# A change to a kernel

A Trainium2 kernel in raw Bass. Each change is traced through the code before it is run; then its result is given, and at the end why.

## The inputs

From the reference program:

~~~python
D_MODEL = 1024
BATCH = 1
SEQ = 256
DEPTH = 2
DEC_BATCH = 8
DEC_SEQ = 4
PAST_LEN = 2048
PAGE_SIZE = 128
HEAD_DIM = 64
ROT_DIM = HEAD_DIM // 4
ROPE_THETA = 500000.0
EPS = 1e-6
Q_BLOCK = 128
H_DSA = 4
D_DSA = H_DSA * HEAD_DIM
H_IDX = 8
D_IDX = 64
TOPK_MAX = 256
DIL_PATTERNS = ((128, 1), (512, 4), (2048, 16))
N_DIL_GROUPS = 3
H_PER_DIL = 2
H_DIL = H_PER_DIL * N_DIL_GROUPS
D_DIL = H_DIL * HEAD_DIM
H_SSD = 6
P_SSD = HEAD_DIM
D_SSD = H_SSD * P_SSD
G_SSD = 2
N_SSD = 128
CONV_W = 4
CONV_DIM = D_SSD + 2 * G_SSD * N_SSD
CHUNK = 128
D_MIX = D_DSA + D_DIL + D_SSD
SPLIT_SIZES = (D_DSA, D_DSA, D_DSA, D_DSA, H_IDX * D_IDX, D_IDX, H_IDX,
               D_DIL, D_DIL, D_DIL, D_DIL, D_SSD, CONV_DIM, H_SSD)
D_PROJ = 4 * D_DSA + H_IDX * D_IDX + D_IDX + H_IDX + 4 * D_DIL + D_SSD + CONV_DIM + H_SSD
kernel_name = 'hybrid_dsa_dilated_ssd_decode_step'
~~~

The reference program's inputs, by name, type and shape:

~~~text
x_prompt: float32 [1, 256, 1024]
x_sample: float32 [8, 4, 1024]
cache_dsa_kv: float32 [2, 160, 128, 2, 4, 64]
cache_dsa_kidx: float32 [2, 160, 128, 64]
cache_dil0: float32 [2, 8, 128, 2, 2, 64]
cache_dil1: float32 [2, 8, 512, 2, 2, 64]
cache_dil2: float32 [2, 8, 2048, 2, 2, 64]
state_conv: float32 [2, 8, 3, 896]
state_ssd: float32 [2, 8, 6, 64, 128]
page_table: int32 [8, 16]
final_norm_w: float32 [1024]
norm_w: float32 [2, 1024]
w_in: float32 [2, 1024, 4430]
w_out: float32 [2, 1024, 1024]
conv_w: float32 [2, 4, 896]
conv_b: float32 [2, 896]
dt_bias: float32 [2, 6]
a_log: float32 [2, 6]
d_skip: float32 [2, 6]
ssd_norm_w: float32 [2, 384]
~~~

## The kernel

This version passes the check below. Parts that the changes do not touch are left out, as marked.

~~~python
from contextlib import ExitStack
import numpy as np
import concourse.bass as bass
from concourse import mybir
F32 = mybir.dt.float32
BF16 = mybir.dt.bfloat16
F16 = mybir.dt.float16
I32 = mybir.dt.int32
ALU = mybir.AluOpType
ACT = mybir.ActivationFunctionType
AX = mybir.AxisListType
P = 128
DEPTH = 2
D_MODEL = 1024
KT = D_MODEL // P
TP = 256
NB, NQ = 8, 4
TS = NB * NQ
T = TP + TS
# ... lines 20 to 32 left out
QI, KI, QA, XBC, KA, ZZ, QC, KC, VC, GC, VA, GA = 0, 4, 5, 7, 14, 16, 19, 22, 25, 28, 31, 33
NTILE = 35
NXBC = 7
NW = NTILE + KT
WSLOTS = 4
# ... lines 38 to 43 left out
ROPED = [QI, QI + 1, QI + 2, QI + 3, KI, QA, QA + 1, KA, KA + 1, QC, QC + 1, QC + 2, KC, KC + 1, KC + 2]
# ... lines 45 to 48 left out
BITS = 31
NCOUNT = BITS + 1
PARTNER = [i + 8 if i < 8 else i - 8 if i < 16 else i for i in range(32)]
# ... lines 52 to 69 left out
NKV, KREC, VREC = 8, 320, 256
# ... lines 71 to 73 left out
RING = ([("page", n) for n in range(KITEMS)] + [("window", n) for n in range(NB)] + [("value", n) for n in range(6)]
        + [(kind, n + (NB if kind == "window" else 6)) for n in range(NB) for kind in ("window", "value")]
        + [("value", n) for n in range(6 + NB, NGRP)])
PLACE = {_item: _at for _at, _item in enumerate(RING)}
def ring_counts():
    used, landed, total, n = [], [], [0] * NKV, 0
    for at, (kind, i) in enumerate(RING):
# ... lines 81 to 96 left out
def bank_plan():
# ... lines 98 to 100 left out
    def proj(i):
        use(f"proj{i}", i if i < 2 else 3 if i == 2 else (i - 1) % 2)
# ... lines 103 to 120 left out
    use("newsegs", 7)
    for n in range(NCOUNT):
        use(f"count{n}", 4)
# ... lines 124 to 131 stand in the diff
        if h % 2 == 0:
            use(f"y{h // 2}", 7)
    for name, bank in (("dk", 6), ("msk0", 2), ("msk1", 3), ("msk2", 5), ("msk3", 4), ("msk4", 7), ("dnt", 7), ("ss0", 3), ("ss1", 5),
# ... lines 135 to 142 left out
    for m in range(KT):
# ... lines 144 to 146 left out
    for name, bank in uses:
        plan[name] = (bank, count[bank])
# ... lines 149 to 160 stand in the diff
for _b, _k in enumerate(bank_plan()[1]):
    PER[f"filled{_b}"] = PER[f"drained{_b}"] = _k
def build(nc, a):
    plan, _ = bank_plan()
    with ExitStack() as ctx:
# ... lines 166 to 172 left out
        fnw = sb("fnw", [P, KT])
        ptab = sb("ptab", [1, NPTAB], I32)
        x = sb("x", [P, KT, T])
        xn = sb("xn", [P, KT, T])
        rstd = sb("rstd", [P, T])
# ... lines 178 to 183 stand in the diff
        wi = sb("wi", [P, 2, 32])
        witok = sb("witok", [P, 2, 8])
# ... lines 186 to 193 left out
        lim = sb("lim", [P, 2])
# ... lines 195 to 222 left out
        ad = sb("ad", [64, T])
        adt = sb("adt", [P, 3, 64])
        nacs = sb("nacs", [P, 3, 6])
        dec = sb("dec", [P, 3, 6])
        xw = sb("xw", [P, 3, 384])
        xwf = xw[:, :, :].rearrange("p t n -> p (t n)")
        sp = xw[0:6, :, 0:T]
        xws = sb("xws", [P, 3, 384])
# ... lines 231 to 233 left out
        ebc = sb("ebc", [P, 6, 10])
        ea = sb("ea", [P, 2, T])
        dsn = ea[0:32, :, :].rearrange("p a t -> p (a t)")[:, 0:384].rearrange("p (g n) -> p g n", g=3)
        pns = ea[0:32, :, :].rearrange("p a t -> p (a t)")[:, 384:512]
        qs = ea[:, 0, 0:256].rearrange("p (b q h) -> p b q h", b=NB, q=NQ)
        cs = sb("cs", [P, 2, 160])
        cbs = sb("cbs", [32, 64])
        lg = cacc[:, :, 0:T]
# ... lines 242 to 248 stand in the diff
        def filled(use):
            return S[f"filled{plan[use][0]}"]
        def drained(use):
            return S[f"drained{plan[use][0]}"]
        def nth(layer, what, n=None):
            if n is None:
                what, n = f"filled{plan[what][0]}", plan[what][1] + 1
            return layer * PER[what] + n
        def before(layer, use):
            return layer * PER[f"filled{plan[use][0]}"] + plan[use][1]
        class Chain:
            def __init__(self, semaphore):
                self.semaphore, self.n = semaphore, 0
            def next(self):
                self.n += 1
                return self.semaphore
        def C(name, lo=0, hi=None, rows=slice(0, P)):
            o, wd = _C[name]
            return const[rows, o + lo:o + (wd if hi is None else hi)]
        def B(name, rows=slice(0, P)):
            o, wd = _B[name]
            return bconst[rows, o:o + wd]
        def prmc(L, name, i=0, rows=slice(0, P)):
            o = PR[name][0] + i
            return prm[rows, L, o:o + 1]
        def ptile(i, lo=0, hi=T, rows=slice(0, P)):
            return pt[rows, slot_of(i), lo:hi]
        def half(h2):
            return slice(64 * h2, 64 * h2 + 64)
        def each(ap, m):
            return ap.unsqueeze(2).to_broadcast([ap.shape[0], ap.shape[1], m])
        def mid(ap, n):
            return ap.unsqueeze(1).to_broadcast([ap.shape[0], n, ap.shape[1]])
        def ident(n):
            return C("ident", 0, n, slice(0, n))
        rows_of = lambda tt: 128 if tt < 2 else TS
        toks_of = lambda tt: (tt * P, tt * P + rows_of(tt))
        def mix(k):
# ... lines 287 to 292 stand in the diff
            if layer or at >= NKV:
                what, n = USED[at - NKV]
                l = layer if at >= NKV else layer - 1
                engine.wait_ge(S[what] if n else filled(what), nth(l, what, n))
            s = at % NKV
            what, item = RING[at]
# ... lines 299 to 309 left out
        def after(engine, kind, layer, item):
            at = PLACE[item] + NKV
            layer, at = (layer, at) if at < len(RING) else (layer + 1, at - len(RING))
# ... lines 313 to 316 left out
        def _(sync):
# ... lines 318 to 335 left out
            for L in range(DEPTH):
# ... lines 337 to 362 left out
                for m in range(KT):
                    next_w(NTILE + m)
            for n in range(2):
                sync.wait_ge(S["y_normed"], 4 * n + 4)
                sync.dma_start(a["y"][:, 4 * n:4 * n + 4, :], xn[:, 4 * n:4 * n + 4, :]).then_inc(S["y_out"], 16)
            sync.wait_ge(S["y_out"], 32)
# ... lines 369 to 374 stand in the diff
                load_item(pool, POOL, 0, item)
            for L in range(DEPTH):
# ... lines 377 to 393 left out
                def masked(b):
                    if b >= 2:
# ... lines 396 to 413 stand in the diff
                    for h2 in range(2):
                        q = ptile(QC + g, TP, T, half(h2)).rearrange("p (b q) -> p b q", q=NQ)
                        place = qcz[half(h2), :].rearrange("p (g b q n) -> p g b q n", g=3, b=NB, n=32)[:, g, :, :, QCZ0 + h2]
                        pool.tensor_copy(place, q).then_inc(S["qcz_ready"], 1)
                for g in range(3):
# ... lines 419 to 426 stand in the diff
                masked(2)
                masked(3)
                consumed(*RING[40:44])
# ... lines 430 to 447 left out
        def _(act):
# ... lines 449 to 463 left out
            for L in range(DEPTH):
                chain = Chain(S["act_chain"])
                def evac(i):
# ... lines 467 to 567 left out
                def token_states(tt):
                    r = slice(0, rows_of(tt))
                    act.wait_ge(filled(f"bt{tt}"), nth(L, f"bt{tt}"))
                    act.activation(btok[r, tt, :], bank_of(f"bt{tt}")[r, 0:256], ACT.Copy).then_inc(drained(f"bt{tt}"), 1)
                evac(16)
                token_states(0)
# ... lines 574 to 602 stand in the diff
                act.wait_ge(filled("y2"), nth(L, "y2"))
                for t in range(3):
                    act.wait_ge(S["y_ready"], nth(L, "y_ready", t + 1))
                    act.activation(xwf[:, t * T:(t + 1) * T], ptile(ZZ + t), ACT.Square).then_inc(S["ysq"], 1)
                act.wait_ge(S["sexp_in"], nth(L, "sexp_in", 1))
                act.activation(srow[:, :], srow[:, :], ACT.Exp, bias=st4[:, 1:2], accum_out=st4[:, 2:3]).then_inc(S["sexp"], 1)
# ... lines 609 to 657 left out
                act.sem_clear(S["act_chain"])
        @block.tensor
        def _(pe):
            pe.wait_ge(S["ones_set"], 1)
            def mm(out, lhsT, rhs, start=True, stop=True, **k):
                return pe.matmul(out, lhsT, rhs, start=start, stop=stop, skip_group_check=True, **k)
# ... lines 664 to 672 left out
            for L in range(DEPTH):
                def bit_count(n):
                    pe.wait_ge(drained(f"count{n}"), before(L, f"count{n}"))
                    out = bank_of(f"count{n}")
                    pe.wait_ge(S["cnt_ready"], nth(L, "cnt_ready", n + 1))
                    mm(out[:, 0:1], seg[:, 0, :], cnt[:, 0:1]).then_inc(filled(f"count{n}"), 1)
                def weights(i):
# ... lines 680 to 703 stand in the diff
                    c, g, p = chunk_of(u)
                    for n in (2 * u, 2 * u + 1):
# ... lines 706 to 747 left out
                def windows(item, out, columns, start, stop):
                    b = item % NB
                    at = PLACE["window", item]
# ... lines 751 to 758 left out
                def window_keys(b):
                    if b == 0:
                        pe.wait_ge(S["qcz_ready"], nth(L, "qcz_ready", 6))
                        pe.wait_ge(drained("dk"), before(L, "dk"))
                    ins = windows(b, bank_of("dk"), qcz, True, True)
                    if b < NB - 1:
                        ins.then_inc(S["kv_used"], 1)
                    else:
                        ins.then_inc(filled("dk"), 1)
# ... lines 768 to 779 left out
                def token_rows(name, tt, first, n):
                    lo, hi = toks_of(tt)
# ... lines 782 to 850 left out
                def value_group(grp):
                    at = PLACE["value", grp]
# ... lines 853 to 856 left out
                    for r, (b, j) in enumerate(pages_of(KITEMS + grp)):
                        rows = slice(32 * (b // 2), 32 * (b // 2) + 32)
# ... lines 859 to 902 left out
                pe.wait_ge(drained("newsegs"), before(L, "newsegs"))
                out = bank_of("newsegs")
# ... lines 905 to 911 stand in the diff
                for tt in range(3):
# ... lines 913 to 926 stand in the diff
                    for hp in range(2):
# ... lines 928 to 971 stand in the diff
                    for c in range(2):
# ... lines 973 to 978 stand in the diff
                    if h % 2 == 0:
                        ins.then_inc(S["yh_used"], 1)
                    else:
                        ins.then_inc(filled(f"y{h // 2}"), 1)
                    if h + 2 < 6:
                        bc(h + 2)
                def state_sum(b):
                    pe.wait_ge(S["xwb_ready"], nth(L, "xwb_ready", b + 1))
                    pe.wait_ge(drained(f"ss{b}"), before(L, f"ss{b}"))
                    out = bank_of(f"ss{b}")
# ... lines 989 to 1011 stand in the diff
                    pe.wait_ge(drained(f"msk{c}"), before(L, f"msk{c}"))
                    mm(bank_of(f"msk{c}")[:, :], B("expand", rows), maskbf[rows, 0:512]).then_inc(filled(f"msk{c}"), 1)
# ... lines 1014 to 1022 stand in the diff
                for g in range(3):
                    ins = mm(bank_of("dnt")[:, g * 32:(g + 1) * 32], qcbd[:, g, :, :].rearrange("p q n -> p (q n)"),
                             ptile(KC + g, TP, T))
# ... lines 1026 to 1113 left out
                def output(m, ks):
                    if ks[0] == 5:
                        wt = weights(NTILE + m)
                        pe.wait_ge(drained(f"out{m}"), before(L, f"out{m}"))
                    else:
                        wt = w[:, (L * NW + NTILE + m) % WSLOTS, :, :]
# ... lines 1120 to 1150 left out
        def _(dve):
# ... lines 1152 to 1163 left out
            for L in range(DEPTH):
                chain = Chain(S["dve_chain"])
                tt_, ts_, stt = dve.tensor_tensor, dve.tensor_scalar, dve.scalar_tensor_tensor
                def scaled_evac(i):
                    dve.wait_ge(filled(f"proj{i}"), nth(L, f"proj{i}"))
                    tt_(ptile(i), bank_of(f"proj{i}")[:, 0:T], rstd[:, :], ALU.mult).then_inc(drained(f"proj{i}"), 1)
                def rope(n):
# ... lines 1171 to 1182 stand in the diff
                        dve.tensor_copy(ptile(i, rows=half(1)), ptile(i, rows=half(0))).then_inc(S["roped"], 1)
# ... lines 1184 to 1189 stand in the diff
                    dve.tensor_copy(tails[:, n, 0:3], cin[:, n % 2, TP:TP + 3]).then_inc(chain.next(), 1)
                    dve.tensor_copy(tails[:, n, 3:].rearrange("p (b j) -> p b j", j=3),
                                       cin[:, n % 2, 3 + TP:].rearrange("p (b j) -> p b j", j=7)[:, :, 4:7]).then_inc(chain.next(), 1)
                    ts_(o, cin[:, n % 2, 0:COUT], prmc(L, "cw", 4 * n), prmc(L, "cb", n), ALU.mult, ALU.add).then_inc(chain.next(), 1)
# ... lines 1194 to 1254 left out
                def new_scores():
                    dve.wait_ge(filled("knt"), nth(L, "knt"))
                    stt(out=xn4[:, :], in0=bank_of("knt")[:, 0:32], scalar=QSCALE, in1=C("dsel"),
                        op0=ALU.mult, op1=ALU.mult).then_inc(drained("knt"), 1)
                    dve.wait_ge(drained("knt"), nth(L, "knt"))
                    dve.tensor_reduce(srow[:, NPG * P:], xn4[:, :].rearrange("p (b k) -> p k b", b=NB), AX.X, ALU.add).then_inc(chain.next(), 1)
                    dve.wait_ge(S["dve_chain"], chain.n)
# ... lines 1262 to 1399 left out
                tt_(sc[96:128, 512:516], bank_of("newsegs")[96:128, 0:4], C("newmask", rows=slice(96, 128)), ALU.add).then_inc(drained("newsegs"), 1)
# ... lines 1401 to 1403 left out
                def decay_columns():
                    dve.wait_ge(filled("ad"), nth(L, "ad"))
# ... lines 1406 to 1411 stand in the diff
                    ts_(nacs[0:32, 2, :], adt[0:32, 2, 0:6], -1.0, None, ALU.mult).then_inc(chain.next(), 1)
                    dve.wait_ge(S["dve_chain"], chain.n)
                def weighted_inputs(*tiles):
                    for tt in tiles:
                        r = slice(0, rows_of(tt))
                        dve.wait_ge(filled(f"xs{tt}"), nth(L, f"xs{tt}"))
                        src = bank_of(f"xs{tt}")
                        tt_(xw[r, tt, :].rearrange("p (h n) -> p h n", h=6), src[r, 0:384].rearrange("p (h n) -> p h n", h=6),
                               each(adt[r, tt, 32:38], 64), ALU.mult).then_inc(drained(f"xs{tt}"), 1)
# ... lines 1421 to 1439 stand in the diff
                            dve.wait_ge(S["yh_used"], nth(L, "yh_used", h // 2))
                        else:
                            dve.wait_ge(filled(f"y{(h - 2) // 2}"), nth(L, f"y{(h - 2) // 2}"))
                    dve.wait_ge(filled(f"bc{h}"), nth(L, f"bc{h}"))
                    src = bank_of(f"bc{h}")
                    tt_(lg[:, h % 2, 0:TP].rearrange("p (c i) -> p c i", c=2), src[:, 0:TP].rearrange("p (c i) -> p c i", c=2),
                           mid(C("trij"), 2), ALU.add).then_inc(chain.next(), 1)
                    tt_(lg[0:32, h % 2, TP:T], src[0:32, TP:T], C("trijs", rows=slice(0, 32)), ALU.add).then_inc(S["lin"], 1)
                def g_mul(h):
                    g = h // 3
                    cb = bank_of("cb")
# ... lines 1451 to 1476 stand in the diff
                             each(ebc[:, :, 2 + b], 64), ALU.mult).then_inc(chain.next(), 1)
                    dve.wait_ge(S["dve_chain"], chain.n)
                    tt_(state[:, b, :], state[:, b, :], bank_of(f"ss{b}")[:, 0:384], ALU.add).then_inc(drained(f"ss{b}"), 1)
                def prompt_state_out():
                    tt_(h1.rearrange("p (h n) -> p h n", h=6), h1.rearrange("p (h n) -> p h n", h=6),
# ... lines 1482 to 1516 left out
                def window_probs():
                    dve.wait_ge(S["sdexp"], nth(L, "sdexp", 1))
                    for g in range(3):
                        tt_(dx[:, g, :].rearrange("p (b k) -> p b k", b=NB), mid(drow[:, g, P:], NB),
# ... lines 1521 to 1623 stand in the diff
                dve.wait_ge(S["dve_chain"], chain.n)
                tt_(lim[:, 1:2], lim[:, 0:1], src[:, 1:2], ALU.subtract).then_inc(drained("ties"), 1)
                dve.wait_ge(drained("ties"), nth(L, "ties"))
                stt(out=eqs[:, :], in0=cum, scalar=lim[:, 1:2], in1=eqs[:, :], op0=ALU.is_le, op1=ALU.mult).then_inc(chain.next(), 1)
                dve.wait_ge(S["dve_chain"], chain.n)
# ... lines 1629 to 1635 stand in the diff
                    dve.wait_ge(drained(f"ks{c}"), nth(L, f"ks{c}"))
                    tt_(srow[:, c * 512:(c + 1) * 512], srow[:, c * 512:(c + 1) * 512], src[:, :], ALU.add).then_inc(drained(f"msk{c}"), 1)
                dve.wait_ge(filled("msk4"), nth(L, "msk4"))
                src = bank_of("msk4")
                tt_(srow[:, NPG * P:], srow[:, NPG * P:], src[:, 0:4], ALU.add).then_inc(drained("msk4"), 1)
# ... lines 1641 to 1698 left out
                for hp in range(2):
                    for h2 in range(2):
                        rows = half(h2)
# ... lines 1702 to 1711 left out
                dve.sem_clear(S["dve_chain"])
# ... lines 1713 to 1717 left out
def constants():
# ... lines 1719 to 1728 left out
    cos, sin = np.ones((P, T)), np.zeros((P, T))
# ... lines 1730 to 1736 left out
    put("lastp", np.tile((i == P - 1)[:, None], (1, P)))
    put("trij", past.T)
    s = np.arange(TS)
    same = s[:, None] // NQ == s[None, :] // NQ
# ... lines 1741 to 1856 left out
~~~

## The check

Each version is built for the chip and then run in the instruction-level simulator with its race detector on. The run must end, and the outputs must be finite and agree with the reference within bounds. A version can fail by a data race, a semaphore race, a deadlock, NaN or inf, wrong values, a read of memory that it has not written, or a refusal by the build. The simulator fills memory that was never written with NaN and refuses most reads of bytes that still belong to an earlier tile. The race detector takes semaphore waits and drains, with what follows from them, as order. Queue order serves between TensorE's matmuls and transposes, except in the row-tile case below; on another engine it does not order a compute instruction's write after an earlier compute instruction's read, whatever the distance. It also counts as data races, when nothing orders them, two engines on one PSUM bank and 32-partition quadrant, reads included; two matmuls from different row tiles of one tiling mode into one bank and quadrant; and two Pool instructions in which different Q7 cores both read or both write the same 16 partitions, the cores being counted from each operand's start partition. A wait on an engine's compute instruction covers its earlier compute instructions. Most reads of SBUF or PSUM bytes last written under another tensor's name are refused, padding included.

## Change 1, to the kernel above

~~~diff
--- before.py
+++ after.py
@@ -124,8 +124,8 @@
     use("ties", 4)
     for i in range(16, NTILE):
         proj(i)
-    for name, bank in (("ad", 7), ("xs0", 5), ("bt0", 3), ("bt1", 2), ("xs2", 6), ("xs1", 7), ("bt2", 3), ("knt", 6), ("cb", 2),
-                       ("lastj", 6), ("cbs", 6), ("st0", 5), ("st1", 3)):
+    for name, bank in (("ad", 7), ("xs0", 5), ("bt0", 3), ("bt1", 2), ("xs2", 6), ("xs1", 7), ("bt2", 3), ("cb", 2),
+                       ("lastj", 6), ("cbs", 6), ("knt", 6), ("st0", 5), ("st1", 3)):
         use(name, bank)
     for h in range(6):
         use(f"bc{h}", (3, 5)[h % 2])
@@ -149,12 +149,12 @@
         count[bank] += 1
     return plan, count
 PER = {
-    "rstd_ready": 1, "sq_ready": 8, "sq_used": 7, "y_normed": 8, "xw_ready": 8, "xn_free": 7, "xn_ready": 8, "roped": 15, "ssum_ready": 1, "root_ready": 1,
+    "rstd_ready": 1, "sq_ready": 8, "sq_used": 7, "y_normed": 8, "xw_ready": 8, "xn_free": 7, "xn_ready": 8, "roped": 15, "shuffled": 7, "ssum_ready": 1, "root_ready": 1,
     "qs_ready": 1, "relu_used": 1, "prelu_used": 8, "cnt_ready": NCOUNT + 1, "cin_used": 7, "tanhed": 7, "conved": 7,
     "qz_ready": 1, "qcz_zero": 1, "so_sel": 1, "qcz_ready": 6, "qcbd_ready": 6, "mask_ready": 1, "sexp_in": 1, "sexp": 1, "px_ready": 1,
     "pexp_in": 2, "pexp": 2, "pprob": 2, "pv0_done": 1, "dexp_in": 2, "dexp": 2, "dprob": 2,
     "sdexp_in": 1, "sdexp": 1, "sdprob": 1, "sd_inv": 1, "ysq_done": 1, "dt_in": 1, "dt_e": 1, "ad_ready": 1, "adt_ready": 1,
-    "dec_ready": 1, "xws_ready": 1, "ea_ready": 6, "lin": 6, "lexp": 6, "g_ready": 6, "yh_used": 3, "dn_used": 1,
+    "dec_ready": 1, "xws_ready": 2, "ebc_ready": 6, "lin": 6, "lexp": 6, "g_ready": 17, "yh_used": 3, "dn_used": 1,
     "y_ready": 3, "ysq": 3, "mix_b": 1, "xwb_ready": 8, "kv_used": KV_USED,
     "feat_out": 64, "ki_out": 16, "state_in": 16, "tail_out": 16, "h_out": 32, "copied": 16 * 24,
 }
@@ -178,6 +178,7 @@
         w = sb("w", [P, WSLOTS, KT, P])
         pt = sb("pt", [P, PSLOTS, T])
         tmp = sb("tmp", [P, T])
+        partner = (tmp, rstd)
         misc = sb("misc", [64, T])
         vtok = sb("vtok", [P, 3, 640])
         kv = sb("kv", [P, NKV, 4 * KREC])
@@ -242,7 +243,7 @@
         cum = ea[:, :, :].rearrange("p a t -> p (a t)")[:, 0:SEG]
         bank = [ctx.enter_context(nc.psum_tensor(f"bank{i}", [P, 512], F32)) for i in range(8)]
         S = {name: ctx.enter_context(nc.semaphore(name))
-             for name in ("x_in0", "x_in1", "ptab_in", "prm_in", "cst_in", "const_in", "ones_set", "zeroed", "act_chain", "dve_chain", "y_out",
+             for name in ("x_in0", "x_in1", "ptab_in", "prm_in", "cst_in", "const_in", "ones_set", "zeroed", "act_chain", "dve_chain", "pool_chain", "y_out",
                           *[f"w_in{n}" for n in range(WSLOTS)], *[f"kv_in{n}" for n in range(NKV)], *PER)}
         def bank_of(use):
             return bank[plan[use][0]]
@@ -287,6 +288,8 @@
             return ptile(GA + k) if k < 2 else ptile(GC + k - 2) if k < 5 else ptile(ZZ + k - 5)
         def w_count(layer, i):
             return 16 * ((layer * NW + i) // WSLOTS + 1)
+        def g_count(h):
+            return min(3 * h + 3, PER["g_ready"])
         def landed(layer, at):
             return layer * LANDED_ALL[at % NKV] + LANDED[at]
         def load_item(engine, kind, layer, at):
@@ -369,6 +372,7 @@
         @block.gpsimd
         def _(pool):
             POOL = mybir.EngineType.Pool
+            chain = Chain(S["pool_chain"])
             pool.wait_ge(S["ptab_in"], 16)
             for i, item in enumerate((1, 3, 5, 7)):
                 pool.wait_ge(filled(f"proj{i}"), nth(0, f"proj{i}"))
@@ -396,18 +400,42 @@
                         pool.wait_ge(filled(f"ss{b - 2}"), nth(L, f"ss{b - 2}"))
                     pool.tensor_scalar(xwb[:, b % 2, :], xws[0:32, 2, :], C("bm", b, b + 1, slice(0, 32)), None,
                                        ALU.mult).then_inc(S["xwb_ready"], 1)
+                def rope(n):
+                    i, s = ROPED[n], partner[n % 2][:, :]
+                    pool.wait_ge(S["shuffled"], nth(L, "shuffled", n - 7))
+                    pool.tensor_tensor(s, s, C("sin"), ALU.mult).then_inc(chain.next(), 1)
+                    pool.tensor_tensor(ptile(i), ptile(i), C("cos"), ALU.mult).then_inc(chain.next(), 1)
+                    pool.wait_ge(S["pool_chain"], chain.n)
+                    pool.tensor_tensor(ptile(i), ptile(i), s, ALU.add).then_inc(S["roped"], 1)
+                def state_inputs():
+                    for tt in range(3):
+                        pool.wait_ge(drained(f"xs{tt}"), nth(L, f"xs{tt}"))
+                    pool.wait_ge(S["dec_ready"], nth(L, "dec_ready", 1))
+                    for tt in range(3):
+                        r = slice(0, rows_of(tt))
+                        pool.tensor_tensor(xws[r, tt, :].rearrange("p (h n) -> p h n", h=6), xw[r, tt, :].rearrange("p (h n) -> p h n", h=6),
+                                           each(dec[r, tt, :], 64), ALU.mult).then_inc(S["xws_ready"] if tt else chain.next(), 1)
+                def y_gated(t):
+                    pool.wait_ge(drained(f"y{t}"), nth(L, f"y{t}"))
+                    pool.wait_ge(drained(f"proj{ZZ + t}"), nth(L, f"proj{ZZ + t}"))
+                    pool.tensor_tensor(ptile(ZZ + t), ptile(XBC + t), ptile(ZZ + t), ALU.mult).then_inc(S["y_ready"], 1)
+                rope(8)
                 keep(0, "proj16")
                 pool.wait_ge(S["roped"], nth(L, "roped", 9))
                 feat(KI, KI + 1, 0, "ki_out")
                 feat(KA, KA + 2, 1)
                 keep(1, "proj17")
+                state_inputs()
                 keep(2, "proj18")
-                pool.wait_ge(S["xws_ready"], nth(L, "xws_ready", 1))
+                pool.wait_ge(S["xws_ready"], nth(L, "xws_ready", 2))
                 masked(0)
                 masked(1)
                 keep(3, "proj19")
+                rope(9)
                 keep(4, "proj20")
+                rope(10)
                 keep(5, "proj21")
+                rope(11)
                 pool.wait_ge(S["roped"], nth(L, "roped", 12))
                 pool.wait_ge(S["qcz_zero"], nth(L, "qcz_zero", 1))
                 for g in range(3):
@@ -419,8 +447,16 @@
                     for h2 in range(2):
                         q = ptile(QC + g, TP, T, half(h2)).rearrange("p (b q) -> p b q", q=NQ)
                         pool.tensor_copy(qcbd[half(h2), g, :, h2:2 * NB:2], q.rearrange("p b q -> p q b")).then_inc(S["qcbd_ready"], 1)
+                pool.wait_ge(S["qcz_ready"], nth(L, "qcz_ready", 6))
+                pool.wait_ge(S["qcbd_ready"], nth(L, "qcbd_ready", 6))
+                rope(12)
                 keep(6, "proj23")
+                y_gated(0)
+                rope(13)
                 keep(7, "proj24")
+                rope(14)
+                y_gated(1)
+                y_gated(2)
                 consumed(*RING[32:40])
                 pool.wait_ge(S["roped"], nth(L, "roped", 15))
                 feat(KC, KC + 3, 5)
@@ -574,29 +610,33 @@
                 token_states(1)
                 evac(17)
                 token_states(2)
-                evac(18)
                 act.wait_ge(S["adt_ready"], nth(L, "adt_ready", 1))
+                act.wait_ge(drained("lastj"), nth(L, "lastj"))
                 act.activation(dec[:, 0:2, :], dec[:, 0:2, :], ACT.Exp).then_inc(chain.next(), 1)
                 act.activation(dec[0:32, 2, :], dec[0:32, 2, :], ACT.Exp).then_inc(S["dec_ready"], 1)
+                evac(18)
                 evac(19)
                 act.wait_ge(filled("cbs"), nth(L, "cbs"))
                 act.activation(cbs[:, :], bank_of("cbs")[0:32, 0:64], ACT.Copy).then_inc(drained("cbs"), 1)
+                evac(20)
                 act.wait_ge(filled("st0"), nth(L, "st0"))
                 act.wait_ge(filled("st1"), nth(L, "st1"))
                 act.activation(h1, bank_of("st0")[:, 0:384], ACT.Copy).then_inc(drained("st0"), 1)
                 act.activation(hfin, bank_of("st1")[:, 0:384], ACT.Copy).then_inc(drained("st1"), 1)
-                evac(20)
                 def ssd_exp(h):
                     act.wait_ge(filled(f"bc{h}"), nth(L, f"bc{h}"))
                     src = bank_of(f"bc{h}")
                     if h >= 2:
-                        act.wait_ge(S["g_ready"], nth(L, "g_ready", h - 1))
+                        act.wait_ge(S["g_ready"], nth(L, "g_ready", g_count(h - 2)))
                     act.wait_ge(S["lin"], nth(L, "lin", h + 1))
-                    act.activation(ea[:, h % 2, :], src[:, 0:T], ACT.Exp).then_inc(S["ea_ready"], 1)
+                    act.activation(ea[:, h % 2, :], src[:, 0:T], ACT.Exp).then_inc(drained(f"bc{h}"), 1)
                     for c in range(2):
                         act.activation(lg[:, h % 2, c * P:(c + 1) * P], lg[:, h % 2, c * P:(c + 1) * P], ACT.Exp,
                                           bias=nacs[:, c, h:h + 1]).then_inc(chain.next(), 1)
                     act.activation(lg[0:32, h % 2, TP:T], lg[0:32, h % 2, TP:T], ACT.Exp, bias=nacs[0:32, 2, h:h + 1]).then_inc(S["lexp"], 1)
+                    act.wait_ge(drained(f"bc{h}"), nth(L, f"bc{h}"))
+                    act.activation(ebc[:, h, 0:2], ea[:, h % 2, 127:256:128], ACT.Copy).then_inc(chain.next(), 1)
+                    act.activation(ebc[:, h, 2:10], ea[:, h % 2, TP + NQ - 1:T:NQ], ACT.Copy).then_inc(S["ebc_ready"], 1)
                 for h in range(6):
                     ssd_exp(h)
                     evac(21 + h)
@@ -680,24 +720,21 @@
                     slot = (L * NW + i) % WSLOTS
                     pe.wait_ge(S[f"w_in{slot}"], w_count(L, i))
                     return w[:, slot, :, :]
-                def proj(i, *counts):
-                    at = {len(counts): (3, 7)[:len(counts)], 3: (2, 5, 7)}[len(counts)]
-                    wt = weights(i)
-                    pe.wait_ge(drained(f"proj{i}"), before(L, f"proj{i}"))
-                    out = bank_of(f"proj{i}")
-                    for k in range(KT):
+                def proj(i, lo=0, hi=KT):
+                    wt = w[:, (L * NW + i) % WSLOTS, :, :]
+                    if lo == 0:
+                        weights(i)
+                        pe.wait_ge(drained(f"proj{i}"), before(L, f"proj{i}"))
+                    for k in range(lo, hi):
                         if i == 0:
                             pe.wait_ge(S["xw_ready"], nth(L, "xw_ready", k + 1))
                         if i == LATE_ROOT:
                             pe.wait_ge(S["xn_ready"], nth(L, "xn_ready", k + 1))
-                        ins = mm(out[:, 0:T], wt[:, k, :], xn[:, k, :], start=(k == 0), stop=(k == KT - 1))
+                        ins = mm(bank_of(f"proj{i}")[:, 0:T], wt[:, k, :], xn[:, k, :], start=(k == 0), stop=(k == KT - 1))
                         if i == LATE_ROOT - 1 and k < KT - 1:
                             ins.then_inc(S["xn_free"], 1)
-                        if k in at and k < KT - 1:
-                            bit_count(counts[at.index(k)])
-                    ins.then_inc(filled(f"proj{i}"), 1)
-                    if KT - 1 in at:
-                        bit_count(counts[-1])
+                    if hi == KT:
+                        ins.then_inc(filled(f"proj{i}"), 1)
                 def turn(out, in_, n):
                     return pe.transpose(out, in_, ident(n))
                 def page_pair(u):
@@ -905,7 +942,9 @@
                 for g in range(2):
                     ins = mm(out[96:128, 0:4], wi[:, g, :], relun[:, 4 * g:4 * g + 4], start=(g == 0), stop=(g == 1))
                 ins.then_inc(filled("newsegs"), 1)
-                proj(16, 0, 1, 2)
+                proj(16, 0, 5)
+                bit_count(0)
+                proj(16, 5)
                 pe.wait_ge(S["ad_ready"], nth(L, "ad_ready", 1))
                 pe.wait_ge(drained("ad"), before(L, "ad"))
                 out = bank_of("ad")
@@ -913,14 +952,52 @@
                     lo, hi = toks_of(tt)
                     ins = turn(out[0:hi - lo, tt * 64:(tt + 1) * 64], ad[:, lo:hi], 64)
                 ins.then_inc(filled("ad"), 1)
+                bit_count(1)
                 pe.wait_ge(S["conved"], nth(L, "conved", 7))
                 token_rows("xs", 0, XBC, 3)
                 token_rows("bt", 0, XBC + 3, 2)
                 token_rows("bt", 1, XBC + 3, 2)
                 token_rows("xs", 2, XBC, 3)
-                proj(17, 3, 4, 5)
+                proj(17, 0, 1)
+                bit_count(2)
+                proj(17, 1, 6)
+                bit_count(3)
+                proj(17, 6)
                 token_rows("xs", 1, XBC, 3)
                 token_rows("bt", 2, XBC + 3, 2)
+                bit_count(4)
+                pe.wait_ge(drained("cb"), before(L, "cb"))
+                out = bank_of("cb")
+                for g in range(2):
+                    for c in range(2):
+                        ins = mm(out[:, g * 256 + c * P:g * 256 + (c + 1) * P], ptile(XBC + 3 + g, c * P, (c + 1) * P),
+                                 ptile(XBC + 5 + g, c * P, (c + 1) * P))
+                ins.then_inc(filled("cb"), 1)
+                pe.wait_ge(drained("ad"), nth(L, "ad"))
+                pe.wait_ge(drained("lastj"), before(L, "lastj"))
+                out = bank_of("lastj")
+                for c in range(2):
+                    mm(out[:, 6 * c:6 * c + 6], C("lastp"), adt[:, c, 0:6])
+                mm(out[0:32, 12:18], C("last", rows=slice(0, 32)), adt[0:32, 2, 0:6]).then_inc(filled("lastj"), 1)
+                bit_count(5)
+                proj(18, 0, 4)
+                bit_count(6)
+                proj(18, 4)
+                bit_count(7)
+                proj(19, 0, 4)
+                bit_count(8)
+                proj(19, 4)
+                bit_count(9)
+                pe.wait_ge(drained("cbs"), before(L, "cbs"))
+                out = bank_of("cbs")
+                for g in range(2):
+                    ins = mm(out[0:32, g * 32:g * 32 + 32], ptile(XBC + 3 + g, TP, T), ptile(XBC + 5 + g, TP, T))
+                ins.then_inc(filled("cbs"), 1)
+                proj(20, 0, 3)
+                bit_count(10)
+                proj(20, 3, 7)
+                bit_count(11)
+                proj(20, 7)
                 pe.wait_ge(S["roped"], nth(L, "roped", 9))
                 pe.wait_ge(drained("knt"), before(L, "knt"))
                 for b in range(NB):
@@ -928,44 +1005,28 @@
                         ins = mm(bank_of("knt")[32 * (b // 2):32 * (b // 2) + 32, 0:32], qz[:, hp, b, :], ptile(KA + hp, TP, T),
                                  start=(b % 2 == 0 and hp == 0), stop=(b % 2 == 1 and hp == 1))
                 ins.then_inc(filled("knt"), 1)
-                pe.wait_ge(drained("cb"), before(L, "cb"))
-                out = bank_of("cb")
-                for g in range(2):
-                    for c in range(2):
-                        ins = mm(out[:, g * 256 + c * P:g * 256 + (c + 1) * P], ptile(XBC + 3 + g, c * P, (c + 1) * P),
-                                 ptile(XBC + 5 + g, c * P, (c + 1) * P))
-                ins.then_inc(filled("cb"), 1)
-                proj(18, 6, 7, 8)
-                pe.wait_ge(drained("ad"), nth(L, "ad"))
-                pe.wait_ge(drained("lastj"), before(L, "lastj"))
-                out = bank_of("lastj")
-                for c in range(2):
-                    mm(out[:, 6 * c:6 * c + 6], C("lastp"), adt[:, c, 0:6])
-                mm(out[0:32, 12:18], C("last", rows=slice(0, 32)), adt[0:32, 2, 0:6]).then_inc(filled("lastj"), 1)
-                proj(19, 9, 10, 11)
-                pe.wait_ge(drained("cbs"), before(L, "cbs"))
-                out = bank_of("cbs")
-                for g in range(2):
-                    ins = mm(out[0:32, g * 32:g * 32 + 32], ptile(XBC + 3 + g, TP, T), ptile(XBC + 5 + g, TP, T))
-                ins.then_inc(filled("cbs"), 1)
-                pe.wait_ge(S["xws_ready"], nth(L, "xws_ready", 1))
-                pe.wait_ge(drained("bt2"), nth(L, "bt2"))
-                for c in range(2):
+                def prompt_states(c):
+                    pe.wait_ge(drained(f"bt{c}"), nth(L, f"bt{c}"))
+                    pe.wait_ge(S["xws_ready"], nth(L, "xws_ready", 1))
                     pe.wait_ge(drained(f"st{c}"), before(L, f"st{c}"))
                     out = bank_of(f"st{c}")
                     for g in range(2):
                         ins = mm(out[:, g * 192:(g + 1) * 192], btok[:, c, g * P:(g + 1) * P], xws[:, c, g * 192:(g + 1) * 192])
                     ins.then_inc(filled(f"st{c}"), 1)
-                proj(20, 12, 13, 14)
+                prompt_states(0)
+                bit_count(12)
+                prompt_states(1)
                 def bc(h):
                     pe.wait_ge(drained(f"bc{h}"), before(L, f"bc{h}"))
                     mm(bank_of(f"bc{h}")[:, 0:T], C("ident", h, h + 1, slice(0, 6)).to_broadcast([6, P]), ad[0:6, :]).then_inc(filled(f"bc{h}"), 1)
-                def head(h):
+                def head(h, n):
                     r, hs = half(h % 2), slice(h * 64, h * 64 + 64)
-                    pe.wait_ge(S["g_ready"], nth(L, "g_ready", h + 1))
+                    pe.wait_ge(S["g_ready"], nth(L, "g_ready", g_count(h)))
                     if h == 0:
                         pe.wait_ge(drained("st0"), nth(L, "st0"))
                         pe.wait_ge(S["state_in"], nth(L, "state_in", 16))
+                    if h == 5:
+                        pe.wait_ge(drained("cb"), nth(L, "cb"))
                     if h % 2 == 0:
                         pe.wait_ge(drained(f"y{h // 2}"), before(L, f"y{h // 2}"))
                     y = bank_of(f"y{h // 2}")
@@ -973,6 +1034,7 @@
                         mm(y[r, c * P:(c + 1) * P], xw[:, c, hs], lg[:, h % 2, c * P:(c + 1) * P], start=(c == 0))
                     mm(y[r, TP:T], xw[0:32, 2, hs], lg[0:32, h % 2, TP:T], start=False)
                     mm(y[r, P:TP], h1[:, hs], cs[:, h % 2, 0:P], start=False)
+                    bit_count(n)
                     for b in range(NB):
                         ins = mm(y[r, TP + NQ * b:TP + NQ * b + NQ], state[:, b, hs],
                                  cs[:, h % 2, P + NQ * b:P + NQ * b + NQ], start=False)
@@ -989,23 +1051,43 @@
                     for g in range(2):
                         ins = mm(out[:, g * 192:(g + 1) * 192], btok[0:32, 2, g * P:(g + 1) * P], xwb[:, b % 2, g * 192:(g + 1) * 192])
                     ins.then_inc(filled(f"ss{b}"), 1)
-                bc(0)
-                bc(1)
                 def value_groups(lo, hi):
                     for grp in range(lo, hi):
                         value_group(grp)
-                for h in range(6):
-                    proj(21 + h, *range(15 + 3 * h, min(18 + 3 * h, BITS + 1)))
-                    head(h)
+                bc(0)
+                bit_count(13)
+                bc(1)
+                proj(21, 0, 3)
+                bit_count(14)
+                proj(21, 3)
+                head(0, 15)
+                for h in range(1, 5):
+                    if h < 4:
+                        bit_count(13 + 3 * h)
+                    else:
+                        bit_count(25)
+                    proj(21 + h, 0, 5)
+                    bit_count(14 + 3 * h)
+                    proj(21 + h, 5)
+                    head(h, 15 + 3 * h)
+                proj(26, 0, 2)
+                bit_count(28)
+                proj(26, 2, 6)
+                bit_count(29)
+                proj(26, 6)
+                head(5, 30)
                 window_keys(0)
-                window_keys(1)
+                bit_count(31)
+                for b in range(1, 6):
+                    window_keys(b)
                 pe.wait_ge(drained("ties"), before(L, "ties"))
                 out = bank_of("ties")
                 pe.wait_ge(S["cnt_ready"], nth(L, "cnt_ready", NCOUNT + 1))
                 mm(out[:, 0:1], seg[:, 0, :], cnt[:, 0:1])
                 mm(out[:, 1:2], seg[:, 1, :], cnt[:, 1:2]).then_inc(filled("ties"), 1)
-                for b in range(2, 6):
-                    window_keys(b)
+                window_keys(6)
+                window_keys(7)
+                proj(27, 0, 2)
                 pe.wait_ge(S["mask_ready"], nth(L, "mask_ready", 1))
                 for c in range(4):
                     rows = slice(32 * c, 32 * c + 32)
@@ -1014,9 +1096,7 @@
                 rows = slice(96, 128)
                 pe.wait_ge(drained("msk4"), before(L, "msk4"))
                 mm(bank_of("msk4")[:, 0:4], B("expand", rows), maskbf[rows, 512:516]).then_inc(filled("msk4"), 1)
-                window_keys(6)
-                window_keys(7)
-                proj(27)
+                proj(27, 2)
                 pe.wait_ge(S["qcbd_ready"], nth(L, "qcbd_ready", 6))
                 pe.wait_ge(S["roped"], nth(L, "roped", 15))
                 pe.wait_ge(drained("dnt"), before(L, "dnt"))
@@ -1171,12 +1251,13 @@
                     i = ROPED[n]
                     rows = half(0) if i == KI else slice(0, P)
                     dve.wait_ge(drained(f"proj{i}"), nth(L, f"proj{i}"))
-                    dve.stream_shuffle(tmp[rows, :], ptile(i, rows=rows), PARTNER).then_inc(chain.next(), 1)
-                    dve.wait_ge(S["dve_chain"], chain.n)
-                    tt_(tmp[rows, :], tmp[rows, :], C("sin", rows=rows), ALU.mult).then_inc(chain.next(), 1)
+                    s = tmp[rows, :]
+                    dve.stream_shuffle(s, ptile(i, rows=rows), PARTNER).then_inc(chain.next(), 1)
+                    dve.wait_ge(S["dve_chain"], chain.n)
+                    tt_(s, s, C("sin", rows=rows), ALU.mult).then_inc(chain.next(), 1)
                     tt_(ptile(i, rows=rows), ptile(i, rows=rows), C("cos", rows=rows), ALU.mult).then_inc(chain.next(), 1)
                     dve.wait_ge(S["dve_chain"], chain.n)
-                    ins = tt_(ptile(i, rows=rows), ptile(i, rows=rows), tmp[rows, :], ALU.add)
+                    ins = tt_(ptile(i, rows=rows), ptile(i, rows=rows), s, ALU.add)
                     if i == KI:
                         ins.then_inc(chain.next(), 1)
                         dve.wait_ge(S["dve_chain"], chain.n)
@@ -1184,6 +1265,12 @@
                     else:
                         ins.then_inc(S["roped"], 1)
                     dve.wait_ge(S["roped"], nth(L, "roped", n + 1))
+                def shuffle(n):
+                    i = ROPED[n]
+                    dve.wait_ge(drained(f"proj{i}"), nth(L, f"proj{i}"))
+                    if n >= 10:
+                        dve.wait_ge(S["roped"], nth(L, "roped", n - 1))
+                    dve.stream_shuffle(partner[n % 2][:, :], ptile(i), PARTNER).then_inc(S["shuffled"], 1)
                 def conv(n):
                     dve.wait_ge(drained(f"proj{XBC + n}"), nth(L, f"proj{XBC + n}"))
                     o = cacc[:, n % 2, 0:COUT]
@@ -1406,6 +1493,7 @@
                     src = bank_of("ad")
                     dve.tensor_copy(adt[:, 0:2, :], src[:, 0:128].rearrange("p (t n) -> p t n", t=2)).then_inc(chain.next(), 1)
                     dve.tensor_copy(adt[0:32, 2, :], src[0:32, 128:192]).then_inc(drained("ad"), 1)
+                def decay_signs():
                     dve.wait_ge(S["dve_chain"], chain.n)
                     dve.wait_ge(drained("ad"), nth(L, "ad"))
                     ts_(nacs[:, 0:2, :], adt[:, 0:2, 0:6], -1.0, None, ALU.mult).then_inc(chain.next(), 1)
@@ -1421,19 +1509,8 @@
                 def decays():
                     dve.wait_ge(filled("lastj"), nth(L, "lastj"))
                     src = bank_of("lastj")
-                    tt_(dec[:, 0:2, :], src[:, 0:12].rearrange("p (t n) -> p t n", t=2), nacs[:, 0:2, :], ALU.add).then_inc(chain.next(), 1)
+                    tt_(dec[:, 0:2, :], src[:, 0:12].rearrange("p (t n) -> p t n", t=2), nacs[:, 0:2, :], ALU.add).then_inc(S["adt_ready"], 1)
                     tt_(dec[0:32, 2, :], src[0:32, 12:18], nacs[0:32, 2, :], ALU.add).then_inc(drained("lastj"), 1)
-                    dve.wait_ge(S["dve_chain"], chain.n)
-                    dve.wait_ge(drained("lastj"), nth(L, "lastj"))
-                    dve.memset(lim[:, 0:1], 0.0).then_inc(S["adt_ready"], 1)
-                def state_inputs():
-                    dve.wait_ge(drained("xs1"), nth(L, "xs1"))
-                    dve.wait_ge(drained("xs2"), nth(L, "xs2"))
-                    dve.wait_ge(S["dec_ready"], nth(L, "dec_ready", 1))
-                    for tt in range(3):
-                        r = slice(0, rows_of(tt))
-                        tt_(xws[r, tt, :].rearrange("p (h n) -> p h n", h=6), xw[r, tt, :].rearrange("p (h n) -> p h n", h=6),
-                               each(dec[r, tt, :], 64), ALU.mult).then_inc(S["xws_ready"] if tt == 2 else chain.next(), 1)
                 def lin(h):
                     if h >= 2:
                         if h % 2 == 0:
@@ -1451,26 +1528,16 @@
                     if h == 0:
                         dve.wait_ge(filled("cb"), nth(L, "cb"))
                         dve.wait_ge(drained("cbs"), nth(L, "cbs"))
-                    dve.wait_ge(S["ea_ready"], nth(L, "ea_ready", h + 1))
-                    dve.tensor_copy(ebc[:, h, 0:2], ea[:, h % 2, 127:256:128]).then_inc(chain.next(), 1)
-                    dve.tensor_copy(ebc[:, h, 2:10], ea[:, h % 2, TP + NQ - 1:T:NQ]).then_inc(drained(f"bc{h}"), 1)
-                    tt_(cs[:, h % 2, :], ea[:, h % 2, P:T], ptile(XBC + 5 + g, P, T), ALU.mult).then_inc(chain.next(), 1)
+                    dve.wait_ge(drained(f"bc{h}"), nth(L, f"bc{h}"))
+                    tt_(cs[:, h % 2, :], ea[:, h % 2, P:T], ptile(XBC + 5 + g, P, T), ALU.mult).then_inc(S["g_ready"], 1)
                     dve.wait_ge(S["lexp"], nth(L, "lexp", h + 1))
-                    tt_(lg[:, h % 2, 0:TP], lg[:, h % 2, 0:TP], cb[:, g * 256:(g + 1) * 256], ALU.mult).then_inc(drained("cb") if h == 5 else chain.next(), 1)
-                    tt_(lg[0:32, h % 2, TP:T], lg[0:32, h % 2, TP:T], cbs[:, g * 32:g * 32 + 32], ALU.mult).then_inc(chain.next(), 1)
-                    dve.wait_ge(S["dve_chain"], chain.n)
-                    if h == 5:
-                        dve.wait_ge(drained("cb"), nth(L, "cb"))
-                    dve.memset(lim[:, 0:1], 0.0).then_inc(S["g_ready"], 1)
+                    tt_(lg[:, h % 2, 0:TP], lg[:, h % 2, 0:TP], cb[:, g * 256:(g + 1) * 256], ALU.mult).then_inc(drained("cb") if h == 5 else S["g_ready"], 1)
+                    tt_(lg[0:32, h % 2, TP:T], lg[0:32, h % 2, TP:T], cbs[:, g * 32:g * 32 + 32], ALU.mult).then_inc(S["g_ready"], 1)
                 def y_out(t):
                     dve.wait_ge(filled(f"y{t}"), nth(L, f"y{t}"))
                     src = bank_of(f"y{t}")
                     stt(out=ptile(XBC + t), in0=ptile(XBC + t), scalar=prmc(L, "ds", t), in1=src[:, 0:T],
                              op0=ALU.mult, op1=ALU.add).then_inc(drained(f"y{t}"), 1)
-                    dve.wait_ge(drained(f"y{t}"), nth(L, f"y{t}"))
-                    dve.wait_ge(drained(f"proj{ZZ + t}"), nth(L, f"proj{ZZ + t}"))
-                    tt_(ptile(ZZ + t), ptile(XBC + t), ptile(ZZ + t), ALU.mult).then_inc(S["y_ready"], 1)
-                    dve.wait_ge(S["y_ready"], nth(L, "y_ready", t + 1))
                 def state_out(b):
                     dve.wait_ge(filled(f"ss{b}"), nth(L, f"ss{b}"))
                     tt_(state[:, b, :].rearrange("p (h n) -> p h n", h=6), state[:, b, :].rearrange("p (h n) -> p h n", h=6),
@@ -1521,103 +1588,106 @@
                                bsel.rearrange("p (b k) -> p b k", b=NB), ALU.mult).then_inc(S["sdprob"] if g == 2 else chain.next(), 1)
                     dve.reciprocal(st4b[:, 3:4], st4b[:, 2:3]).then_inc(S["sd_inv"], 1)
                 compare(0)
+                shuffle(8)
                 settle(0)
                 compare(1)
-                rope(8)
+                decay_columns()
                 settle(1)
                 compare(2)
+                decay_signs()
+                weighted_inputs(0)
                 settle(2)
                 compare(3)
-                decay_columns()
+                weighted_inputs(2)
                 settle(3)
                 compare(4)
-                weighted_inputs(0, 2)
+                weighted_inputs(1)
                 settle(4)
                 compare(5)
+                decays()
                 settle(5)
                 compare(6)
-                weighted_inputs(1)
-                new_scores()
                 settle(6)
                 compare(7)
                 settle(7)
                 compare(8)
                 settle(8)
                 compare(9)
-                decays()
                 settle(9)
                 compare(10)
-                state_inputs()
+                shuffle(9)
                 settle(10)
                 compare(11)
                 settle(11)
                 compare(12)
-                rope(9)
+                shuffle(10)
+                new_scores()
                 settle(12)
                 compare(13)
+                lin(0)
                 settle(13)
                 compare(14)
+                lin(1)
+                g_mul(0)
                 settle(14)
                 compare(15)
-                lin(0)
+                shuffle(11)
                 settle(15)
                 compare(16)
-                g_mul(0)
-                lin(1)
+                g_mul(1)
                 settle(16)
                 compare(17)
-                rope(10)
+                lin(2)
                 settle(17)
                 compare(18)
+                shuffle(12)
                 settle(18)
                 compare(19)
-                g_mul(1)
-                lin(2)
+                g_mul(2)
                 settle(19)
                 compare(20)
-                rope(11)
+                y_out(0)
+                lin(3)
                 settle(20)
                 compare(21)
-                y_out(0)
+                shuffle(13)
                 settle(21)
                 compare(22)
-                g_mul(2)
-                lin(3)
+                g_mul(3)
                 settle(22)
                 compare(23)
+                lin(4)
                 settle(23)
                 compare(24)
-                rope(12)
+                shuffle(14)
                 settle(24)
                 compare(25)
-                g_mul(3)
-                lin(4)
+                g_mul(4)
                 settle(25)
                 compare(26)
+                y_out(1)
+                lin(5)
                 settle(26)
                 compare(27)
-                y_out(1)
                 settle(27)
                 compare(28)
-                g_mul(4)
-                lin(5)
+                g_mul(5)
                 settle(28)
                 compare(29)
                 settle(29)
                 compare(30)
-                rope(13)
                 settle(30)
                 compare(31)
-                g_mul(5)
+                y_out(2)
                 settle(31)
                 bound = tb[:, BITS % 2:BITS % 2 + 1].bitcast(F32)
                 ts_(hit[:, :], sc[:, :], bound, 0.0, ALU.is_gt, ALU.add, accum_out=cnt[:, 0:1]).then_inc(chain.next(), 1)
                 ts_(eqs[:, :], sc[:, :], bound, None, ALU.is_equal).then_inc(chain.next(), 1)
                 dve.wait_ge(S["dve_chain"], chain.n)
+                dve.wait_ge(S["ebc_ready"], nth(L, "ebc_ready", 6))
                 dve.tensor_tensor_scan(cum, eqs[:, :], eqs[:, :], 0.0, ALU.add, ALU.max).then_inc(chain.next(), 1)
                 dve.wait_ge(S["dve_chain"], chain.n)
                 dve.tensor_copy(cnt[:, 1:2], cum[:, SEG - 1:SEG]).then_inc(S["cnt_ready"], 1)
-                y_out(2)
                 dve.wait_ge(filled("ties"), nth(L, "ties"))
                 src = bank_of("ties")
                 ts_(lim[:, 0:1], src[:, 0:1], -1.0, float(TOPK_S), ALU.mult, ALU.add).then_inc(chain.next(), 1)
@@ -1629,7 +1699,6 @@
                 tt_(hit[:, :], hit[:, :], eqs[:, :], ALU.add).then_inc(chain.next(), 1)
                 dve.wait_ge(S["dve_chain"], chain.n)
                 ts_(maskbf[:, :], hit[:, :], -NEG, NEG, ALU.mult, ALU.add).then_inc(S["mask_ready"], 1)
-                rope(14)
                 for c in range(4):
                     dve.wait_ge(filled(f"msk{c}"), nth(L, f"msk{c}"))
                     src = bank_of(f"msk{c}")
~~~

### Trace

1. The diff, in order.
- `bank_plan`: `knt` moves behind `lastj` and `cbs` in bank 6.
- `PER`: `shuffled` 7, `xws_ready` 2, `ebc_ready` 6, `g_ready` 17; `ea_ready` goes.
- `partner = (tmp, rstd)`, `pool_chain` and `g_count` are new.
- Pool takes the multiplies of ropes 8 to 14, `state_inputs` and `y_gated`, plus two waits before `rope(12)`.
- ACT: the `dec` exponentials move ahead of `evac(18)`, `evac(20)` ahead of the `st` copies; it drains `bc{h}` and writes `ebc`.
- PE: `proj` splits by k, bit counts are spread out, `cb`, `lastj`, `cbs`, `knt` and `st` are reordered.
- DVE: `shuffle`, `decay_signs`, direct increments for the `lim` memsets, a new search interleave.

2. Bank 6 plan. PE issues xs2, lastj, cbs, knt, and the plan lists the same order. `knt` waits for `drained("cbs")`, which ACT raises after `evac(19)`. `dk` comes later in both. Bank 3 is bt0, bt2, st1, bc0; bank 5 is xs0, st0, bc1. Both agree with the issue order.

3. Counts. `g_mul(h)` raises `g_ready` three times for h=0..4. For h=5 the middle product raises `drained("cb")`, giving 15+2=17. `g_count` gives 3, 6, 9, 12, 15, 17. `head(5)` also waits for `drained("cb")`. `xws_ready` rises at tt=1 and tt=2, hence 2; tt=0 goes to `pool_chain` and is covered by the wait for tt=1. `shuffled` counts n-7 = 1..7. The Pool chain object lives outside the layer loop and its semaphore is never cleared, so values stay consistent.

4. Can the search deadlock? An operation between `compare(n)` and `settle(n)` may need only PE work issued before `bit_count(n+1)`.
- n=1: `ad` follows bit 0. n=2..4: xs0, xs2 and xs1 precede bits 2, 2 and 4.
- n=5: `lastj` precedes bit 5. n=10: proj19 precedes bit 9.
- n=12: the end of proj20 and `knt` lie between bits 11 and 12; `knt` needs roped 9, from `shuffle(8)` at n=0.
- n=13, 14: `bc(0)` precedes bit 13, `bc(1)` bit 14.
- n=15: proj21 is filled before `head(0, 15)`, whose g_count 3 comes at n=14.
- n=17: `yh_used` 1 and bc2 end head 0, before bit 16.
- n=20: y0 and bc3 end head 1, before bit 19. n=23: head 2 ends before bit 22.
- n=26: head 3 ends before bit 25. n=28: `ssd_exp(5)` follows `evac(25)`, and proj25 precedes bit 27.
- n=31: y2 ends head 5, before bit 31.
Bits 0..31 each appear once: 16 to 24 from h=1..3, then 25, 26, 27, then 28, 29, 30, 31. No cycle.

5. ACT and Pool in that search. ACT waits for `adt_ready` before `evac(18)`; this rises at n=5, while `proj(20)`, the next bank 1 user, is issued after bit 9. Pool's `state_inputs` needs only xs drains and `dec_ready`. `y_gated(0)` needs y0 drained at n=20 and stands before `rope(13)`, whose shuffle is at n=21. `shuffle(14)` needs roped 13, from `rope(12)`, ahead of that. `y_gated(2)` needs `y_out(2)`, which depends on head 5 and not on windows, so the later `consumed` is not in a cycle.

6. Does ACT overwrite `ea` while its own `ebc` copies still read it? Queue order does not settle this. `ssd_exp(2)` waits for lin 3. On DVE `lin(2)` follows `g_mul(1)`, which waits for lexp 2; ACT issued that after the `ebc` copies of head 0, and a wait covers earlier instructions. `lin(3)` follows `g_mul(2)`, `lin(4)` follows `g_mul(3)`, `lin(5)` follows `g_mul(4)`. The WAR is ordered for every head. DVE's own read of `ea` is covered by `g_count(h-2)`.

7. `drained(f"bc{h}")` now rises on ACT's exponential. DVE also reads that bank in `lin(h)`, but ACT waits for lin h+1 first, so the two readers do not collide and PE's next `bc` follows both. The `ebc` copies wait for the same drain, so the ACT RAW is ordered. Slices 127:256:128 and 259:288:4 give 2 and 8 columns, matching `ebc`.

8. The scan writes `cum` over `ea`. The new `ebc_ready` 6 wait covers ACT. DVE's cs read in `g_mul(5)` is covered through g_ready, head 5, filled y2, waited for in `y_out(2)`.

9. Shared shuffle buffers. Shuffle n waits for roped n-1, which is rope n-2, the last user of the same half of `partner`. KA+1 is tile 15, so `shuffle(8)` uses `tmp` after `rope(7)` waited for roped 8. `shuffle(9)` takes `rstd`; the printed reader is `scaled_evac`, long drained. Other users of `rstd` and `tmp` are on left-out lines; `y_ready` 3, behind `rope(14)`, and roped 15 order later ones that use those paths. Increments of `roped` pass from DVE to Pool through `shuffled`, so counts do not mix.

10. Pool as an engine. Operands are SBUF only, as the Trainium skill's PSUM page requires. Its GPSIMD page warns that successive Pool instructions are no barrier between Q7 cores. The half-height copies with `h2 = 1` start at partition 64 and so use other cores than a full-height rope. The two waits for `qcz_ready` 6 and `qcbd_ready` 6 separate them from `rope(12)`; `rope(11)` is separated by roped 12. `rope` itself waits on `pool_chain` before the add. `masked(0)` waits for both `xws_ready` counts.

11. Removed waits. `prompt_states` no longer names bt2, yet `before(L, "st1")` on bank 3 is exactly the bt2 drain, so `state_sum`'s `btok` tile 2 is landed. The in-place exponential on `dec` waits for `adt_ready` and `drained("lastj")`, one for each write. `weighted_inputs` comes after `decay_signs`, which waits for `ad`. Next-layer writes of `dec` and `xw` by DVE follow `shuffle(11)`'s wait for roped 10, issued behind `state_inputs`. A next-layer Pool write of `xws` follows xs drains, which follow the ss7 chain through `xwb_ready`. ACT's squares over `xwf` wait for filled y2 and Pool's `y_ready`.

12. Weighing. No printed line yields a fault. The riskiest new access is the `ebc` read of `ea` before ACT's rewrite two heads later, closed by `act.wait_ge(S["lin"], nth(L, "lin", h + 1))` with `g_mul(h-1)` ahead of `lin(h)`. What remains is hidden aliasing of `rstd`, `tmp` or pt slots. The forecast is a pass; a data race would be the alternative.

Verdict before the run: it passes the check (chance of passing: 80 in 100).

### Result

The version passed the check. It also gave the right result on a Trainium2 chip.

## Why change 1 passed

A near version failed with a data race:

~~~text
RaceCondition: Serialization hazard (Pool instruction with Q7 core 0 reading SBUF partitions 64-79 then Pool instruction with Q7 core 4 reading SBUF partitions 64-79): the earlier instruction is Pool instruction #124 and engine Pool is only synchronized with Pool instructions through #112 when the current instruction issues; two Q7 cores both reading, or both writing, the same 16 SBUF partitions at the same time can corrupt data and hang the Pool engine (seen on trn2 hardware). Make the Pool engine wait for the earlier instruction's completion before it issues the current one.
Earlier instruction:
[cut]
~~~

From that version to this one:

~~~diff
--- before.py
+++ after.py
@@ -448,4 +448,6 @@
                         q = ptile(QC + g, TP, T, half(h2)).rearrange("p (b q) -> p b q", q=NQ)
                         pool.tensor_copy(qcbd[half(h2), g, :, h2:2 * NB:2], q.rearrange("p b q -> p q b")).then_inc(S["qcbd_ready"], 1)
+                pool.wait_ge(S["qcz_ready"], nth(L, "qcz_ready", 6))
+                pool.wait_ge(S["qcbd_ready"], nth(L, "qcbd_ready", 6))
                 rope(12)
                 keep(6, "proj23")
~~~

The easiest place to break was Pool's new `rope(12)`. In front of it stand the twelve half-height copies into `qcz` and `qcbd`. For `h2 = 1` they start at partition 64, so by the message core 0 serves partitions 64-79. `rope(12)` starts at partition 0, where core 4 serves 64-79.

The deciding rule comes from the message: two Q7 cores may not both read, or both write, the same 16 partitions without a completion wait between the two instructions. The GPSIMD page adds that successive Pool instructions are no barrier between cores.

The near version lacked only `pool.wait_ge(S["qcz_ready"], nth(L, "qcz_ready", 6))` and `pool.wait_ge(S["qcbd_ready"], nth(L, "qcbd_ready", 6))`. Its message reports core 0 and then core 4 reading 64-79, the earlier being #124, with Pool synchronized only through #112. The cut message does not name the pair. Likely it is the last `qcbd` copy and the first `rope(12)` multiply: the gap of twelve matches six plus six copies behind the wait for roped 12.

In the other direction, `rope(11)` is separated from the copies by that roped 12 wait. The kernel before the change printed no full-height Pool rope after the copies; DVE did that arithmetic.

The trace in hindsight. The forecast was right. Step 10 decided it: it saw that copies starting at partition 64 use other cores than a full-height rope, and named both waits that separate them from `rope(12)`. The last step ranked the `ebc` read of `ea` as the riskiest access, while the near version broke at the place step 10 closed. Step 9 left `rstd` and `tmp` partly on left-out lines, and step 11 rested the next-layer `xws` order on a loosely stated chain. The simulator pass shows that neither raised a race there; the separate chip result was right.

To carry over. When full-height work moves onto Pool beside copies that start at partition 64, count the Q7 cores from each operand's start and look for a completion wait between the two, even where no data is shared.
